# A change to a kernel

A Trainium2 kernel in raw Bass. Each change is traced through the code before it is run; then its result is given, and at the end why.

## The inputs

From the reference program:

~~~python
D_MODEL = 1024
BATCH = 1
SEQ = 256
DEPTH = 2
DEC_BATCH = 1
DEC_SEQ = 1024
PAST_LEN = 256
GRID_W = 64
N_HEADS = 16
HEAD_DIM = D_MODEL // N_HEADS
WIN_H = 8
WIN_W = 16
Q_BW = WIN_W
KEY_BW = 2 * WIN_W
CTX_QBLOCK = 128
D_FF = ((8 * D_MODEL // 3 + 255) // 256) * 256
N_BANDS = 16
PE_DIM = 1 + 2 * N_BANDS
FILT_W = 64
MOD_SHIFT = 0.05
DECAY_MIN = math.log(1e2) / 1.5
DECAY_MAX = math.log(1e2) / 0.3
N_HY = (DEPTH + 1) // 2
N_NA = DEPTH // 2
ALPHA = (2 * DEPTH) ** 0.25
BETA = (8 * DEPTH) ** -0.25
LN_EPS = 1e-5
kernel_name = "hyena_natten_deepnorm_dit_step"
_drawn_inputs = setup_inputs
def setup_inputs(seed: int = 0) -> dict:
    key = jax.random.key(seed)
    ks = iter(jax.random.split(key, 40))
    f32 = jnp.float32
    def nrm(shape, scale):
        return jax.random.normal(next(ks), shape, f32) * scale
    D = D_MODEL
    return {
        "x_prompt": nrm((BATCH, SEQ, D), 1.0),
        "x_sample": nrm((DEC_BATCH, DEC_SEQ, D), 1.0),
        "cache_k": nrm((DEC_BATCH, N_NA, N_HEADS, PAST_LEN, HEAD_DIM), 1.0),
        "cache_v": nrm((DEC_BATCH, N_NA, N_HEADS, PAST_LEN, HEAD_DIM), 1.0),
        "c": nrm((DEC_BATCH, D), 1.0),
        "c_ctx": nrm((D,), 1.0),
        "ada_w": nrm((DEPTH, D, 6 * D), 0.5 * D ** -0.5),
        "ada_b": nrm((DEPTH, 6 * D), 0.02),
        "ln1_g": 1.0 + nrm((DEPTH, D), 0.02),
        "ln1_b": nrm((DEPTH, D), 0.02),
        "ln2_g": 1.0 + nrm((DEPTH, D), 0.02),
        "ln2_b": nrm((DEPTH, D), 0.02),
        "ffn_w_in": nrm((DEPTH, D, 2 * D_FF), D ** -0.5),
        "ffn_w_out": nrm((DEPTH, D_FF, D), BETA * D_FF ** -0.5),
        "hy_w_in": nrm((N_HY, D, 3 * D), D ** -0.5),
        "hy_sconv_w": nrm((N_HY, 3, 3 * D), 3 ** -0.5),
        "hy_sconv_b": nrm((N_HY, 3 * D), 0.02),
        "hy_pe_w1": nrm((N_HY, PE_DIM, FILT_W), PE_DIM ** -0.5),
        "hy_pe_b1": nrm((N_HY, FILT_W), 0.02),
        "hy_pe_w2": nrm((N_HY, FILT_W, FILT_W), FILT_W ** -0.5),
        "hy_pe_b2": nrm((N_HY, FILT_W), 0.02),
        "hy_pe_w3": nrm((N_HY, FILT_W, 2 * D), FILT_W ** -0.5),
        "hy_sin_freq": 1.0 + nrm((N_HY, 2, FILT_W), 0.1),
        "hy_decay": jax.random.uniform(next(ks), (N_HY, 2 * D), f32, DECAY_MIN, DECAY_MAX),
        "hy_bias": nrm((N_HY, D), 1.0),
        "hy_w_out": nrm((N_HY, D, D), BETA * D ** -0.5),
        "na_w_qkv": nrm((N_NA, D, 3 * D), D ** -0.5),
        "na_rpb": nrm((N_NA, N_HEADS, 2 * WIN_H - 1, 2 * WIN_W - 1), 0.1),
        "na_w_out": nrm((N_NA, D, D), BETA * D ** -0.5),
    }
def setup_inputs(seed=0):
    import zlib
    import numpy as np
    out = dict(_drawn_inputs(seed))
    spreads = {}
    factors = {'cache_k': 8.0, 'cache_v': 7.547, 'na_rpb': 64.0}
    for name, (base, spread) in spreads.items():
        noise = np.random.default_rng([zlib.crc32(name.encode()), seed]).standard_normal(out[name].shape)
        drawn = base * np.exp(spread * noise) if base else spread * noise
        out[name] = __import__('jax').numpy.asarray(drawn.astype(out[name].dtype))
    for name, factor in factors.items():
        out[name] = (out[name] * factor).astype(out[name].dtype)
    return out
~~~

## The kernel

This version passes the check below. Parts that the changes do not touch are left out, as marked.

~~~python
import concourse.bass as bass
from concourse import mybir
from collections import namedtuple
from contextlib import ExitStack
import math
import numpy as np
F32 = mybir.dt.float32
F32R = mybir.dt.float32r
BF16 = mybir.dt.bfloat16
ALU = mybir.AluOpType
ACT = mybir.ActivationFunctionType
AX = mybir.AxisListType
D = 1024
KT = D // 128
LS, LP = 1024, 256
TOK = LS + LP
CHUNKS = ((0, 512), (512, 1024), (1024, TOK))
PARTS = ((0, LS), (LS, TOK))
DFF = 2816
FC = DFF // 256
NH, HD = 16, 64
# ... lines 22 to 29 left out
RPB_H, RPB_W = 23, 63
# ... lines 31 to 37 left out
def hyena_natten_step(nc, t):
    ctx = ExitStack()
    with ctx:
        names = [0]
        def sb(name, shape, dt=F32, where=ctx):
            names[0] += 1
            return where.enter_context(nc.sbuf_tensor(f"{name}_{names[0]}", shape, dt))
        def sem(name, where=ctx):
            names[0] += 1
            if where is ctx:
                return ctx.enter_context(nc.semaphore(f"{name}_{names[0]}"))
            handle = nc.alloc_semaphore(f"{name}_{names[0]}")
            stage_sems.append(handle)
            return handle
# ... lines 52 to 63 left out
        conv_p = par[:, 0:96].rearrange("p (t n) -> p t n", n=4)
# ... lines 65 to 82 left out
        x0_d = dram("x0_d", (KT, 128, TOK))
# ... lines 84 to 90 left out
        w_loaded = [sem("w_loaded0"), sem("w_loaded1")]
        w_hi, w_split, w_used = sem("w_hi"), sem("w_split"), sem("w_used")
        v_out = [sem("v_out0"), sem("v_out1")]
        def at(c, i=None, n=0):
            return c if i is None or n == 0 else i * n + c
        def load_entry(sp, c, src, i=None, n=0, width=1024):
            if c >= 2:
                sp.wait_ge(w_split, at(c - 1, i, n))
            sp.dma_start(raw[:, c % 2, 0:width], src).then_inc(w_loaded[c % 2], 16)
        def split_hi(act, c, i=None, n=0, width=1024, used=None):
            s = c % 2
            act.wait_ge(w_loaded[s], at(16 * (c // 2) + 16, i, 8 * n))
            if used is not None:
                act.wait_ge(w_used, used)
            elif c >= 2:
                act.wait_ge(w_used, at(c - 1, i, n))
            act.activation(wh[:, s, 0:width], raw[:, s, 0:width], ACT.Copy).then_inc(w_hi, 1)
# ... lines 108 to 112 left out
        def products(pe, c, blocks, chunks, start=True, stop=True):
            for c0, c1 in chunks:
                for b, (blk, xh, xl, out) in enumerate(blocks):
                    for term, (w, x) in enumerate(((wh, xh), (wh, xl), (wl, xh))):
                        last = pe.matmul(out[:, c0:c1], w[:, c % 2, blk * 128:blk * 128 + 128], x[:, c0:c1],
                                         start=start and b == 0 and term == 0,
                                         stop=stop and b == len(blocks) - 1 and term == 2)
            return last
# ... lines 121 to 124 left out
        def modulation(dve, done, layer, sc, sh, ln):
            m0 = layer * 48
            scale, shift = mod[:, m0 + sc * 8:m0 + sc * 8 + 8, :], mod[:, m0 + sh * 8:m0 + sh * 8 + 8, :]
            dve.tensor_scalar(aff[:, 0, :, :], scale, 1.0, None, ALU.add).then_inc(done, 1)
            dve.wait_ge(done, 1)
            if ln is None:
                dve.tensor_copy(aff[:, 1, :, :], shift).then_inc(done, 4)
            else:
                g = ln_p[:, ln, :].unsqueeze(2).to_broadcast([128, 8, 2])
                b = ln_p[:, ln + 1, :].unsqueeze(2).to_broadcast([128, 8, 2])
                dve.tensor_tensor(aff[:, 1, :, :], aff[:, 0, :, :], b, ALU.mult).then_inc(done, 1)
                dve.wait_ge(done, 2)
                dve.tensor_tensor(aff[:, 1, :, :], aff[:, 1, :, :], shift, ALU.add).then_inc(done, 1)
                dve.tensor_tensor(aff[:, 0, :, :], aff[:, 0, :, :], g, ALU.mult).then_inc(done, 1)
                dve.tensor_scalar(axs[:, :, :], ln_p[:, ln:ln + 2, :], ALPHA, None, ALU.mult).then_inc(done, 1)
# ... lines 140 to 145 stand in the diff
            sb("arena_f", [128, 25600], F32, st)
            def place(name, at_byte, shape, dt=F32):
                return nc.alloc_sbuf_tensor_at(f"{name}_f", shape, dt, offset=at_byte).ap()
# ... lines 149 to 154 left out
            feats, arg, cyc, hd, hd2 = [place(n, base_a + 5120 * b, [p, TOK])
                                        for b, (n, p) in enumerate((("feats", PE_DIM), ("arg", 128), ("cyc", 128),
# ... lines 157 to 161 left out
            w3h, w3l = [[place(f"{n}{b}", gaps[2 * v + b], [128, 2, 256], F32R) for b in range(2)]
                        for v, n in enumerate(("w3_hi", "w3_lo"))]
# ... lines 164 to 174 left out
            za = place("za", REST, [128, TOK])
            zb = place("zb", REST + 5120, [128, TOK])
            cb = place("silu_c", REST + 10240, [128, 2, 1024])
            acc_a = place("ada_acc", REST + 18432, [128, 24, 2])
# ... lines 179 to 186 stand in the diff
                sem(n, st) for n in ("m_in", "c_in", "cv_in", "ng_in", "mlp_mm", "arg_ok", "dve_s", "silc_ok", "sin_ok", "hs_hi", "hs_ok",
                                     "w3_hi", "w3_ok", "zero")]
            er_in = [sem(f"er_in{b}", st) for b in range(2)]
            er_ok = sem("er_ok", st)
            f_w = [sem(f"f_w{b}", st) for b in range(2)]
            g_out = [sem(f"g_out{b}", st) for b in range(2)]
            ag_in = [sem(f"ag_in{b}", st) for b in range(E_PE)]
            x_in = [sem(f"x_in{k}", st) for k in range(KT)]
            dec_ok, pe_k, win_ok, ker_ok, pq_v, pq_p, ph_ok, pl_ok, dft, odd_ok, spec_ev, pe_c, mod_ok = [
                sem(n, st) for n in ("dec_ok", "pe_k", "win_ok", "ker_ok", "pq_v", "pq_p", "ph_ok", "pl_ok", "dft", "odd_ok",
                                 "spec_ev", "pe_c", "mod_ok")]
            coef, xh_ok, xm_ok, xl_p, xl_v = [sem(n, st) for n in ("coef", "xh_ok", "xm_ok", "xl_p", "xl_v")]
            z_ok, conv, cst, s_ok, fold, tr, th_ok, tl_ok, s_out, x0_out, a_in, cb_in, cb_ok, ad_ok = [
                sem(n, st) for n in ("z_ok", "conv", "cst", "s_ok", "fold", "tr", "th_ok", "tl_ok", "s_out", "x0_out",
                                 "a_in", "cb_in", "cb_ok", "ad_ok")]
# ... lines 202 to 207 stand in the diff
            def made_pq(eng, g):
                if g < PQ_DVE:
                    eng.wait_ge(pq_v, g + 1)
                else:
                    eng.wait_ge(pq_p, g + 1 - PQ_DVE)
            def bank(s):
                return pg[0][:, s % 3 * 512:s % 3 * 512 + 512]
            def gbank(g):
                return pg[1][:, g % 2 * 512:g % 2 * 512 + 512]
            def basis_part(j, hl):
                return bas[j // 5][:, j % 5, hl, :]
            def made_in(s):
                q, j = s // 10, s % 10
# ... lines 221 to 226 stand in the diff
                return xs[k // 4][:, k % 4, hl, :]
            def x_done(eng, k):
                eng.wait_ge((xl_p, xl_v)[k % 2], k // 2 + 1)
            X_AFTER = {1: (0,), 2: (1,), 4: (2,), 5: (3,), 7: (4,), 9: (5, 6, 7)}
            @block.sync
            def _(sp):
                for dst, src in ((feats[:, :], t["feats"]), (w1[:, :], t["pe_w1"]), (fcol[:, :], t["fcol"]),
                                 (w2[:, :], t["pe_w2"])):
                    sp.dma_start(dst, src).then_inc(m_in, 16)
# ... lines 236 to 257 left out
                for dst, src in ((par[:, :], t["par"]), (ident[:, :], t["ident"])):
                    sp.dma_start(dst, src).then_inc(c_in, 16)
                load_entry(sp, 2, wsrc(2))
                load_entry(sp, 3, wsrc(3))
                for s in range(40):
# ... lines 263 to 282 left out
                    sp.wait_ge(spec_ev, 1 + s + 1)
                    a = j // 2
                    for side, tile in enumerate((a, 4 + (a ^ 1)) if j < 8 else (8, 9)):
# ... lines 286 to 288 left out
                    if s == 28:
                        sp.wait_ge(er_ok, 2 * (16 - E_PE))
                        load_entry(sp, ei, wsrc(ei))
                        load_entry(sp, ei + 1, wsrc(ei + 1))
                for b in range(2):
                    sp.wait_ge(g_out[b], 640)
                sp.sem_inc(x0_out, 1)
# ... lines 296 to 301 left out
                load_ada(1)
                for i in range(4):
                    for cc in range(2):
# ... lines 305 to 323 stand in the diff
                pool.memset(eps[:, :], EPS)
                def basis_lo(j):
                    w = basis_width(j)
# ... lines 327 to 333 left out
                def pq_make(g):
# ... lines 335 to 338 left out
                    pool.tensor_tensor(pq[:, g % 2, 0, :], win[:, g % 2, 0, :], win[:, g % 2, 1, :], ALU.add)
# ... lines 340 to 383 left out
            def _(act):
# ... lines 385 to 399 left out
                def window(g):
                    if g >= 2:
                        made_pq(act, g - 2)
                    act.activation(win[:, g % 2, :, :], dec[:, g // 10 % 2, :, :], ACT.Exp,
                                   scale=negt[:, g % 10:g % 10 + 1]).then_inc(win_ok, 1)
# ... lines 405 to 411 left out
                def odd_half(s):
                    act.wait_ge(dft, s + 1)
                    if s >= 2:
                        act.wait_ge(spec_ev, 1 + s - 1)
                    act.activation(odd[s % 2], bank(s)[:, 256:512], ACT.Copy).then_inc(odd_ok, 1)
                def x_high(k):
# ... lines 418 to 422 left out
                    for p, (p0, p1) in enumerate(PARTS):
                        ins = act.activation(xk(k, 0)[:, p0:p1], xr[k // 4][:, k % 4, 1, p0:p1], ACT.Identity,
                                             scale=aff[:, 0, k, p:p + 1], bias=aff[:, 1, k, p:p + 1])
                    ins.then_inc(xh_ok, 1)
# ... lines 427 to 455 left out
                for s in range(40):
# ... lines 457 to 469 left out
                    if q == 3 and j < 2:
                        split_hi(act, ei + j)
# ... lines 472 to 475 left out
                def high(i, cc, r):
                    b0, b1, src = TR[r]
                    act.wait_ge(tr, 1 + i * 6 + (3 * cc + r + 1))
                    act.activation(t_h[:, b0:b1, slice(i * 256 + 128 * cc, i * 256 + 128 * cc + 128)],
                                   src[:, 0:128 * (b1 - b0)].rearrange("p (b c) -> p b c", c=128),
                                   ACT.Copy).then_inc(th_ok, 1)
                for i in range(4):
# ... lines 483 to 492 stand in the diff
                                dst = za
                            elif role == 1:
                                act.wait_ge(x0_out, 1 + i * 32 + 16 * cc)
                                dst = zb
                            else:
                                act.wait_ge(s_out, i * 32 + (16 * cc + 16))
# ... lines 499 to 507 stand in the diff
                def phase(layer, h):
                    n, p = 2 * layer + h, (FILT, 128)[layer]
                    c0, c1 = HALVES[h]
# ... lines 511 to 514 left out
                    dve.tensor_scalar(a, ps_mlp[h][0:p, 0:640], fcol[0:p, layer:layer + 1],
                                      fcol[0:p, layer + 2:layer + 3], ALU.add, ALU.mult).then_inc(dve_s, 1)
                    dve.wait_ge(dve_s, 5 * n + 1)
                    dve.tensor_scalar(c, a, 1.0 / (2 * math.pi), MAGIC, ALU.mult, ALU.add).then_inc(dve_s, 1)
# ... lines 519 to 521 left out
                    dve.scalar_tensor_tensor(a, c, -TWO_PI_HI, a, ALU.mult, ALU.add).then_inc(dve_s, 1)
                    dve.wait_ge(dve_s, 5 * n + 4)
                    dve.scalar_tensor_tensor(a, c, -TWO_PI_LO, a, ALU.mult, ALU.add).then_inc(dve_s, 1)
# ... lines 525 to 529 left out
                dve.sem_inc(spec_ev, 1)
                dve.sem_inc(conv, 1)
                dve.sem_inc(tl_ok, 1)
                def generate(g):
# ... lines 534 to 536 left out
                    if g % 10 in (0, 8):
                        dve.scalar_tensor_tensor(ker, ker, 0.05, gbank(g), ALU.add, ALU.mult).then_inc(zero, 1)
                        dve.wait_ge(zero, g // 10 * 2 + g % 10 // 8 + 1)
                        dve.memset(win[0:1, g % 2, 1, :], 0.0).then_inc(ker_ok, 1)
                    else:
                        dve.scalar_tensor_tensor(ker, ker, 0.05, gbank(g), ALU.add, ALU.mult).then_inc(ker_ok, 1)
# ... lines 543 to 550 left out
                def early_row(n):
# ... lines 552 to 558 left out
                    dve.tensor_tensor_reduce(out=pta[:, :], in0=raw[:, r % 2, :], in1=cb[:, q, :], scale=1.0, scalar=0.0,
                                             op0=ALU.mult, op1=ALU.add, accum_out=acc_e[:, r, q:q + 1]).then_inc(er_ok, 1)
                def combine(s):
# ... lines 562 to 567 left out
                    if j % 2 == 0:
                        ins = dve.tensor_tensor(gout[:, s % 2, 1, :], even, odd[s % 2], ALU.subtract)
                    else:
                        ins = dve.scalar_tensor_tensor(gout[:, s % 2, 1, :], even, -1.0, odd[s % 2], ALU.mult, ALU.add)
                    ins.then_inc(spec_ev, 1)
                def x_low(k):
                    dve.wait_ge(xh_ok, k + 1)
                    r = xr[k // 4][:, k % 4, 1, :]
                    for p, (p0, p1) in enumerate(PARTS):
                        ins = dve.tensor_scalar(r[:, p0:p1], r[:, p0:p1], aff[:, 0, k, p:p + 1], aff[:, 1, k, p:p + 1],
                                                ALU.mult, ALU.add)
                    ins.then_inc(xm_ok, 1)
                    if k % 2:
                        dve.wait_ge(xm_ok, k + 1)
                        dve.tensor_tensor(xk(k, 1), r, xk(k, 0).bitcast(F32), ALU.subtract).then_inc(xl_v, 1)
                for g in range(10):
                    generate(g)
                for s in range(40):
# ... lines 586 to 590 left out
                    if s == ROWS_AT[-1] + 1:
# ... lines 592 to 596 left out
                        dve.tensor_tensor(mod[:, E_PE:16, :], acc_e[:, :, :],
                                          adab[:, E_PE:16].unsqueeze(2).to_broadcast([128, 16 - E_PE, 2]),
                                          ALU.add).then_inc(mod_ok, 1)
# ... lines 600 to 605 left out
                def low(i, cc, r):
                    b0, b1, src = TR[r]
                    dve.wait_ge(th_ok, i * 6 + (3 * cc + r + 1))
                    cs = slice(i * 256 + 128 * cc, i * 256 + 128 * cc + 128)
                    dve.tensor_tensor(t_l[:, b0:b1, cs], src[:, 0:128 * (b1 - b0)].rearrange("p (b c) -> p b c", c=128),
                                      t_h[:, b0:b1, cs].bitcast(F32), ALU.subtract).then_inc(tl_ok, 1)
                def ada_rows(tiles):
                    for n in tiles:
# ... lines 614 to 616 left out
                        for q in range(2):
                            if n or q:
                                dve.wait_ge(ad_ok, 2 * n + q)
                            dve.tensor_tensor_reduce(out=junk, in0=awr[n % 2], in1=cb[:, q, :].rearrange("p (a k) -> p a k", k=128),
                                                     scale=1.0, scalar=0.0, op0=ALU.mult, op1=ALU.add,
                                                     accum_out=acc_a[:, n, q:q + 1]).then_inc(ad_ok, 1)
                for i in range(4):
# ... lines 624 to 633 stand in the diff
                                ins = dve.scalar_tensor_tensor(z[:, p0 + 1:p1], src[:, p0:p1 - 1], w[:, 0, 0:1],
                                                               z[:, p0 + 1:p1], ALU.mult, ALU.add)
                            ins.then_inc(cst, 1)
                            dve.wait_ge(cst, i * 6 + (j + 1))
                            for n, (p0, p1) in enumerate(PARTS):
                                ins = dve.scalar_tensor_tensor(z[:, p0:p1 - 1], src[:, p0 + 1:p1], w[:, 0, 2:3],
                                                               z[:, p0:p1 - 1], ALU.mult, ALU.add)
                            ins.then_inc(conv, 1)
                            if role == 1:
                                dve.wait_ge(conv, 1 + i * 6 + (j + 1))
                                dve.tensor_tensor(zb[:, :], zb[:, :], za[:, :], ALU.mult).then_inc(s_ok, 1)
                                dve.wait_ge(s_ok, i * 2 + (cc + 1))
                                for p0, p1 in PARTS:
                                    h = (p1 - p0) // 2
                                    back = zb[:, p1 - 1:p0 + h - 1:-1]
                                    dve.tensor_tensor(za[:, p0:p0 + h], zb[:, p0:p0 + h], back, ALU.add)
                                    ins = dve.tensor_tensor(za[:, p0 + h:p1], zb[:, p0:p0 + h], back, ALU.subtract)
# ... lines 651 to 657 stand in the diff
                            dve.wait_ge(ad_ok, 48)
                            dve.tensor_tensor(mod[:, 16:40, :], acc_a[:, :, :],
                                              adab[:, 16:40].unsqueeze(2).to_broadcast([128, 24, 2]), ALU.add)
            @block.tensor
            def _(pe):
# ... lines 663 to 695 left out
                def transform(s):
# ... lines 697 to 703 left out
                    if s >= 3:
                        pe.wait_ge(spec_ev, 1 + s - 2)
# ... lines 706 to 708 left out
                    for side in range(2):
                        for k in range(ntaps):
                            blk = (side * ntaps + k) * 128
                            for term, (w, x) in enumerate(((wh_j, ph), (wh_j, pl), (wl_j, ph))):
# ... lines 713 to 727 left out
                    early_part(2 + g // 2, g % 2)
                for s in range(40):
                    for g in made_in(s):
# ... lines 731 to 737 stand in the diff
                    for b in range(b0, b1):
# ... lines 739 to 769 stand in the diff
        with stage() as st:
            base = (nc.sbuf_base + 31) // 32 * 32
            sb("arena_c", [128, 25600], F32, st)
            def place(name, at_byte, shape, dt=F32):
                return nc.alloc_sbuf_tensor_at(f"{name}_c", shape, dt, offset=base + at_byte).ap()
# ... lines 775 to 781 left out
            yt = place("yt", 94208, [128, TOK])
            an = place("anti", 99328, [128, 512])
            yc = nc.alloc_sbuf_tensor_at("y_ctx", [128, 4, 1024], F32, offset=base_a + 8192).ap()
# ... lines 785 to 791 stand in the diff
            x2_l = [nc.alloc_sbuf_tensor_at(f"w2_lo{j}", [128, 1024], F32R, offset=base_a + (75776, 0)[j]).ap() for j in range(2)]
            c_mm, ch_ok, cl_ok, l67_ok, y67_in, h67_ok = [
                sem(n, st) for n in ("c_mm", "ch_ok", "cl_ok", "l67_ok", "y67_in", "h67_ok")]
            g_in, y_out = [sem("g_in0", st), sem("g_in1", st)], [sem("y_out0", st), sem("y_out1", st)]
            pr_ok, y_ok, p_mm = sem("pr_ok", st), sem("y_ok", st), sem("p_mm", st)
            b_in, bh_ok, bl_ok, sx_in, an_ok, yp_ok, ya, yb2, g_ok, ah_ok, al_ok = [
                sem(n, st) for n in ("b_in", "bh_ok", "bl_ok", "sx_in", "an_ok", "yp_ok", "ya", "yb", "g_ok", "ah_ok", "al_ok")]
            sx_in = [sx_in, sem("sx_in1", st)]
            block = st.enter_context(nc.Block())
# ... lines 801 to 815 left out
            def _(sp):
                def load_y(n):
# ... lines 818 to 822 left out
                    src = y_d[n % 2, 0:w // 128, :, n // 2 * 128:n // 2 * 128 + 128].rearrange("f p n -> p f n")
                    sp.dma_start(raw[:, c % 2, 0:w].rearrange("p (f n) -> p f n", n=128), src).then_inc(w_loaded[c % 2], 16)
                def load_inverse(n):
                    if n:
                        sp.wait_ge(bl_ok, n)
                    src = t["inv"][n // 2, :, 1024 * (n % 2):1024 * (n % 2) + 1024] if n < 8 else t["inv_p"]
                    sp.dma_start(ist[:, :], src).then_inc(b_in, 16)
# ... lines 830 to 835 stand in the diff
                            sp.wait_ge(y_out[hf], 32 * 6)
                        load_y(0)
                        load_y(1)
# ... lines 839 to 854 left out
                for c in range(8):
# ... lines 856 to 858 left out
                    sp.dma_start(sx[:, c % 2, TOK:2 * TOK], x0_d[c, :, :]).then_inc(sx_in[c % 2], 16)
# ... lines 860 to 863 left out
            def _(pool):
                def add(f, hf):
# ... lines 866 to 875 left out
                add(8, 0)
                split_lo(pool, e0 + 1, width=768)
                add(8, 1)
                add(9, 0)
                add(9, 1)
# ... lines 881 to 885 left out
            def _(act):
# ... lines 887 to 893 left out
                def inverse_high(f):
                    act.wait_ge(b_in, 16 * f + 16)
                    act.activation(piece(ib_h, f), raw_piece(), ACT.Copy).then_inc(bh_ok, 1)
# ... lines 897 to 902 stand in the diff
                load_spectrum(8, 0)
                load_spectrum(8, 1)
                split_hi(act, e0, width=768)
                load_spectrum(9, 0)
                split_hi(act, e0 + 1, width=768)
# ... lines 908 to 916 left out
                for c in range(8):
# ... lines 918 to 923 left out
                    if c >= 2:
                        split_hi(act, e0 + 2 * c + 3)
                    if c:
                        act.wait_ge(al_ok, c)
                    else:
                        split_hi(act, e0 + 4, used=e0 + 1)
                        split_hi(act, e0 + 5, used=e0 + 2)
                        act.wait_ge(c_mm, 1)
                    act.activation(yt[:, LS:TOK], pc[:, 256 * c:256 * c + 256], ACT.Copy).then_inc(yp_ok, 1)
                    if 1 <= c < 7:
                        split_hi(act, e0 + 2 * c + 4)
                    act.wait_ge(g_ok, c + 1)
# ... lines 936 to 941 stand in the diff
                    else:
                        dve.wait_ge(w_used, ef0 + min(f, 8) + 1)
                    for hf in range(2):
                        c0, c1 = hf * 512, hf * 512 + 512
                        p, m = pf[f % 2][:, c0:c1], pf[f % 2][:, 1024 + c0:1024 + c1]
# ... lines 947 to 952 left out
                        dve.tensor_tensor(y[0], p, gsl[:, hf, 0, :], ALU.mult)
                        dve.tensor_tensor(pr[:, hf, 0, :], m, gsl[:, hf, 1, :], ALU.mult)
                        dve.tensor_tensor(y[1], m, gsl[:, hf, 0, :], ALU.mult)
                        dve.tensor_tensor(pr[:, hf, 1, :], p, gsl[:, hf, 1, :], ALU.mult).then_inc(pr_ok, 1)
# ... lines 957 to 969 left out
                for c in range(8):
# ... lines 971 to 975 left out
                    dve.tensor_tensor(yt[:, 0:512], pi[c % 2][0], an[:, :], ALU.add)
# ... lines 977 to 980 left out
                    dve.scalar_tensor_tensor(yt[:, :], sx[:, c % 2, 0:TOK], hb_p[:, c:c + 1],
                                             yt[:, :], ALU.mult, ALU.add).then_inc(yb2, 1)
                    dve.wait_ge(yb2, c + 1)
                    dve.tensor_tensor(yt[:, :], yt[:, :], sx[:, c % 2, TOK:2 * TOK], ALU.mult).then_inc(g_ok, 1)
                    dve.wait_ge(g_ok, c + 1)
                    dve.wait_ge(ah_ok, c + 1)
                    dve.tensor_tensor(a_l[:, c, :], yt[:, :], a_h[:, c, :].bitcast(F32), ALU.subtract).then_inc(al_ok, 1)
            @block.tensor
# ... lines 989 to 994 stand in the diff
                        for pm in range(2):
                            first = 4 * ((pm + f) % 2)
                            last = products(pe, ef0 + f, [
                                (4 * pm + k, t_h[:, first + k, :], t_l[:, first + k, :],
                                 pf[f % 2][:, pm * 1024:pm * 1024 + 1024]) for k in range(4)], ((0, 512), (512, 1024)))
                    else:
                        for ab in range(2):
                            if ab:
                                pe.wait_ge(pr_ok, 16)
                            for pm in range(2):
                                last = products(pe, ef0 + 8, [
                                    (4 * ab + 2 * pm + k, t_h[:, 8 + k, :], t_l[:, 8 + k, :],
                                     pf[ab][:, pm * 1024:pm * 1024 + 1024]) for k in range(2)], ((0, 512), (512, 1024)))
# ... lines 1008 to 1010 left out
                def second(j):
                    for f in range(8):
                        u = 2 * f + (f + j) % 2
                        blk = slice(128 * f, 128 * f + 128)
                        for term, (w, x) in enumerate(((x2_h[:, j, :], ib_h), (x2_h[:, j, :], ib_l), (x2_l[j], ib_h))):
# ... lines 1016 to 1039 left out
                for c in range(1, 8):
                    for j in range(2):
# ... lines 1042 to 1048 left out
                        if c == 1 and j == 1:
                            pe.wait_ge(bl_ok, 9)
                            pe.wait_ge(pr_ok, 20)
                            pe.wait_ge(cl_ok, 4)
# ... lines 1053 to 1058 stand in the diff
        ORDER = (2, 0, 1)
        shared = []
        def first_att(place):
# ... lines 1062 to 1074 left out
        def load_bias(sp, bias, pair, hh, done):
            for r in range(8):
                table = t["rpb"][pair * 2 + hh, :]
                src = bass.AP(table.tensor, table.offset + ((r + 1) * RPB_W - 15), [[1, 16], [1, 16 * RPB_W]])
                sp.dma_start(bias[16 * r:16 * r + 16, hh, :, :].rearrange("p a b -> p (a b)"), src).then_inc(done, 16)
        def qkv_parts(st, e0, place, pg, px, n2, y_out):
# ... lines 1081 to 1085 left out
            c_in, z_out = [[sem(f"{n}{j}", st) for j in range(2)] for n in ("c_in", "z_out")]
            ch_ok, cl_ok, c_out, zf_ok, zh_ok, zl_ok, v_mm, vh_ok, vl_ok, vf_ok = [
                sem(n, st) for n in ("ch_ok", "cl_ok", "c_out", "zf_ok", "zh_ok", "zl_ok", "v_mm", "vh_ok", "vl_ok", "vf_ok")]
            q_e, k_e, b_e, ms_in, ms_ok = [sem(n, st) for n in ("q_e", "k_e", "b_e", "ms_in", "ms_ok")]
# ... lines 1090 to 1094 left out
            def qkv_sp(sp):
                def cache_in(n):
                    if n < 2:
                        src = t["cache_kt"][8 * n:8 * n + 8, :, :].rearrange("(a h) d k -> (h d) a k", h=2)
                        dst = zf[:, n, 0:1024].rearrange("p (a k) -> p a k", k=256)
                    else:
                        src = t["cache_v"][4 * n - 8:4 * n - 4, :, :, :].rearrange("a k b d -> k a (b d)")
                        dst = zf[:, n - 2, 0:1024].rearrange("p (a k) -> p a k", k=256)
                    sp.dma_start(dst, src).then_inc(c_in[n % 2], 16)
# ... lines 1104 to 1146 left out
                q0, k0, mask, bias = att
# ... lines 1148 to 1184 left out
            def qkv_act(act):
# ... lines 1186 to 1191 left out
                def tile(i, j, kind):
# ... lines 1193 to 1199 left out
                    act.activation(zf[:, j, :], pg[j][:, 0:TOK], ACT.Copy,
                                   scale=1.0 if kind else -HD ** -0.5).then_inc(zf_ok, 1)
# ... lines 1202 to 1268 left out
            def qkv_pe(pe):
# ... lines 1270 to 1284 left out
                with pe.Fori(0, 7) as i:
                    for j in range(2):
                        pe.wait_ge(w_split, i * 2 + (e0 + j + 3))
                        pe.wait_ge(zf_ok, i * 2 + (j + 1))
                        products(pe, e0 + j, [(k, a_h[:, k, :], a_l[:, k, :], pg[j]) for k in range(KT)],
                                 CHUNKS).then_inc(w_used, 1)
# ... lines 1291 to 1306 left out
        def stage_rest(layer, e0):
# ... lines 1308 to 1310 left out
            with stage() as st:
# ... lines 1312 to 1314 left out
                def place(name, at_byte, shape, dt=F32):
                    return nc.alloc_sbuf_tensor_at(f"{name}_l{layer}", shape, dt, offset=base + at_byte).ap()
# ... lines 1317 to 1337 left out
                pg = [st.enter_context(nc.psum_tensor(f"ps_r{layer}{g}", [128, 1536], F32)) for g in range(2)]
                px = st.enter_context(nc.psum_tensor(f"ps_x{layer}", [128, 1024], F32))
                x_in = [sem(f"x_in{k}", st) for k in range(KT)]
                xs_ok, coef1, coef2, xa_ok, y_out = [sem(n, st) for n in ("xs_ok", "coef1", "coef2", "xa_ok", "y_out")]
                silu, gated, hh_ok, hl_ok, out_mm, out_ok = [
                    sem(n, st) for n in ("silu", "gated", "hh_ok", "hl_ok", "out_mm", "out_ok")]
                hl_e, stat_e = sem("hl_e", st), sem("stat_e", st)
                cb_in, cb_ok, aw_in, ad_ok, aw_in2, ad_ok2, md_ok, md_r = [
                    sem(n, st) for n in ("cb_in", "cb_ok", "aw_in", "ad_ok", "aw_in2", "ad_ok2", "md_ok", "md_r")]
# ... lines 1347 to 1356 left out
                def chunk(ln, ci):
# ... lines 1358 to 1380 left out
                def _(sp):
                    src = t["x"] if layer == 0 else x_d
# ... lines 1383 to 1442 left out
                def _(pe):
                    def stat(ln, ci):
# ... lines 1445 to 1453 left out
                        for v, s in enumerate((s1, s2)):
                            for n in range(tiles):
                                o = 512 + 2 * (v * tiles + n)
                                ins = pe.matmul(small[:, o:o + 2], s[:, c0 + 128 * n:c0 + 128 * n + 128], meanw[:, 0:2],
# ... lines 1458 to 1580 left out
                def _(act):
# ... lines 1582 to 1594 left out
                    def modulate(ln, ci, ks):
                        c0, c1 = CHUNKS[chunk(ln, ci)]
                        p = int(c0 >= LS)
                        for k in ks:
                            q = 8 * ci + k
                            act.wait_ge(ln.xn, q + 1)
                            act.activation(a_h[:, k, c0:c1], xt[:, k, c0:c1], ACT.Identity,
                                           scale=aff[:, 0, k, p:p + 1], bias=aff[:, 1, k, p:p + 1]).then_inc(ln.hi, 1)
                            if q >= 2:
                                act.wait_ge(ln.lo, q - 1)
                            act.activation((xm if ln is n1 else xm_e)[:, q % 2, 0:c1 - c0], xt[:, k, c0:c1], ACT.Identity,
                                           scale=aff[:, 0, k, p:p + 1], bias=aff[:, 1, k, p:p + 1]).then_inc(ln.xm_ok, 1)
                    def final(ci, ks):
                        c0, c1 = CHUNKS[order2[ci]]
                        for k in ks:
                            act.wait_ge(n2.xn, 8 * ci + k + 1)
                            act.activation(xt[:, k, c0:c1], xt[:, k, c0:c1], ACT.Identity, scale=ln_p[:, 4 * layer + 2, k:k + 1],
                                           bias=ln_p[:, 4 * layer + 3, k:k + 1]).then_inc(xa_ok, 1)
                    for k in range(KT):
# ... lines 1614 to 1616 left out
                        else:
                            act.activation(xt[:, k, :], xt[:, k, :], ACT.Identity, scale=axs[:, 0, k:k + 1],
                                           bias=axs[:, 1, k:k + 1]).then_inc(xs_ok, 1)
# ... lines 1620 to 1651 left out
                    def step_in(i, e, r):
                        for k in range(2):
# ... lines 1654 to 1667 left out
                            if r is None:
                                for n in range(4 * k, 4 * k + 4):
                                    act.activation(xt[:, n, :], xt[:, n, :], ACT.Identity, scale=axs[:, 0, n:n + 1],
                                                   bias=axs[:, 1, n:n + 1]).then_inc(xa_ok, 1)
# ... lines 1672 to 1702 left out
                def _(pool):
# ... lines 1704 to 1713 left out
                    def low(ln, ci, ks):
                        c0, c1 = CHUNKS[chunk(ln, ci)]
                        for k in ks:
                            q = 8 * ci + k
                            pool.wait_ge(ln.hi, q + 1)
                            pool.wait_ge(ln.xm_ok, q + 1)
                            pool.tensor_tensor(a_l[:, k, c0:c1], (xm if ln is n1 else xm_e)[:, q % 2, 0:c1 - c0], a_h[:, k, c0:c1].bitcast(F32),
                                               ALU.subtract).then_inc(ln.lo, 1)
# ... lines 1722 to 1778 left out
                def _(dve):
# ... lines 1780 to 1909 left out
                    def step_out(i, e, r):
# ... lines 1911 to 1914 left out
                        for m in range(8):
# ... lines 1916 to 1919 left out
                            gate = mod[:, layer * 48 + G2 * 8 + m, :]
                            dve.wait_ge(out_ok, at(8 + 8 * i + m - 7, r, 16))
                            for p, (p0, p1) in enumerate(PARTS):
                                ins = dve.scalar_tensor_tensor(xt[:, m, p0:p1], pg[m % 2][:, p0:p1], gate[:, p:p + 1],
# ... lines 1924 to 1953 left out
        with stage() as st:
# ... lines 1955 to 1958 left out
            def place(name, at_byte, shape, dt=F32):
                return nc.alloc_sbuf_tensor_at(names_of(name), shape, dt, offset=base + at_byte).ap()
# ... lines 1961 to 1966 left out
            q0, k0, mask, bias = shared[0]
# ... lines 1968 to 1976 left out
            bm_ok, turn, turn_v = [sem(n, st) for n in ("bm_ok", "turn", "turn_v")]
# ... lines 1978 to 2061 left out
            def _(pe):
# ... lines 2063 to 2082 left out
                def turn(dst, u, b):
                    return pe.transpose(dst, pb[:, u % U % 4, 128 * b:128 * b + 128], ident[:, :])
# ... lines 2085 to 2293 left out
    conv = np.concatenate([g["hy_sconv_w"][0], g["hy_sconv_b"]], 0).reshape(4, 3, 8, 128)[:, [1, 2, 0]]
    conv = conv.transpose(3, 2, 1, 0).reshape(128, 96)
# ... lines 2296 to 2401 left out
~~~

## The check

Each version is built for the chip and then run in the instruction-level simulator with its race detector on. The run must end, and the outputs must be finite and agree with the reference within bounds. A version can fail by a data race, a semaphore race, a deadlock, NaN or inf, wrong values, a read of memory that it has not written, or a refusal by the build. The simulator fills memory that was never written with NaN and refuses most reads of bytes that still belong to an earlier tile.

## Change 1, to the kernel above

~~~diff
--- before.py
+++ after.py
@@ -140,6 +140,8 @@
             dve.wait_ge(done, 5)
         e0 = 0
         t_h, t_l = [x[:, :, :].rearrange("p k t -> p (k t)").rearrange("p (n d) -> p n d", n=10) for x in (a_h, a_l)]
+        psum = ExitStack()
+        banks = psum.enter_context(nc.psum_tensor("ps_front", [128, 4096], F32))
         with stage() as st:
             ei = E_FILT
             base = (nc.sbuf_base + 31) // 32 * 32
@@ -179,8 +181,7 @@
             tail = [place(f"t_tail{b}", base_a + 40960 * b, [128, 10, D]) for b in range(2)]
             awr = [tail[b][:, 0:8, 896:1024] for b in range(2)]
             junk = tail[0][:, 0:8, 768:896]
-            pg = [st.enter_context(nc.psum_tensor(f"ps_in{g}", [128, 1536], F32)) for g in range(2)]
-            pta = st.enter_context(nc.psum_tensor("ps_tr", [128, 1024], F32))
+            pg, pta = [banks[:, 1536 * g:1536 * g + 1536] for g in range(2)], banks[:, 3072:4096]
             pt, pa = pta[:, 0:512], pta[:, 512:1024]
             pe_ad = pg[1][:, 1024:1024 + 2 * E_PE]
             m_in, c_in, cv_in, ng_in, mlp_mm, arg_ok, dve_s, silc_ok, sin_ok, hs_hi, hs_ok, w3_hi, w3_ok, zero = [
@@ -202,6 +203,9 @@
             a_in = [a_in, sem("a_in1", st)]
             block = st.enter_context(nc.Block())
             TR = ((0, 4, pt), (4, 8, pa), (8, 10, pt))
+            LAST = (3, 1)
+            def before(i, cc):
+                return (i, 0) if cc else (i - 1, 1)
             HALVES = ((0, 640), (640, TOK))
             ps_mlp = (pg[0], pta)
             ROWS_AT = range(9, 9 + 2 * (16 - E_PE))
@@ -221,6 +225,8 @@
                 if q == 3 or j > 7:
                     return ()
                 return range(10 * q + 10 if j == 0 else 10 * q + j + 12, 10 * q + j + 13)
+            def pin(j):
+                return pg[(j + 1) % 2]
             def basis_width(j):
                 return 1024 if j < 8 else 256
             def xk(k, hl):
@@ -305,19 +311,20 @@
                         for role in range(3):
                             j = 3 * cc + role
                             load_entry(sp, ei + 2 + j, wsrc(i * 6 + (ei + 2 + j)), i, 6)
-                            if i < 3 and role == 0:
+                            if i < 3 and role == 1:
                                 load_ada(8 * i + 4 * cc + 2)
                                 load_ada(8 * i + 4 * cc + 3)
                             if role == 2:
                                 sp.wait_ge(s_ok, i * 2 + (cc + 1))
                                 sp.dma_start(s_d[i * 2 + cc, :, :], zb[:, :]).then_inc(s_out, 16)
-                        sp.wait_ge(conv, 1 + i * 6 + (3 * cc + 3))
-                        sp.dma_start(x0_d[i * 2 + cc, :, :], zb[:, :]).then_inc(x0_out, 16)
+                        if (i, cc) != LAST:
+                            sp.wait_ge(conv, 1 + i * 6 + (3 * cc + 3))
+                            sp.dma_start(x0_d[i * 2 + cc, :, :], zb[:, :]).then_inc(x0_out, 16)
                         if 8 * i + 4 * cc + 4 < 24:
                             load_ada(8 * i + 4 * cc + 4)
                             load_ada(8 * i + 4 * cc + 5)
                 sp.wait_ge(s_out, 128)
-                sp.wait_ge(x0_out, 1 + 128)
+                sp.wait_ge(x0_out, 1 + 112)
             @block.gpsimd
             def _(pool):
                 pool.memset(meanw[:, :], 1.0 / D)
@@ -483,10 +490,14 @@
                     for cc in range(2):
                         for role in range(3):
                             j = 3 * cc + role
-                            if role == 2:
-                                high(i, cc, 0)
-                                high(i, cc, 1)
-                            split_hi(act, ei + 2 + j, i, 6)
+                            if role == 0 and i + cc:
+                                for r in range(3):
+                                    high(*before(i, cc), r)
+                            if role == 2 and (i, cc) == LAST:
+                                for r in range(3):
+                                    high(i, cc, r)
+                                split_hi(act, ei + 2 + j, i, 6)
+                                break
                             act.wait_ge(w_used, i * 6 + (ei + j + 1))
                             if role == 0:
                                 act.wait_ge(tr, 1 + i * 6 + 3 * cc)
@@ -499,9 +510,9 @@
                                 act.wait_ge(fold, i * 2 + (cc + 1))
                                 dst = zb
                             tile = conv_p[:, i * 6 + j:i * 6 + j + 1, :]
-                            act.activation(dst[:, :], pg[j % 2][:, 0:TOK], ACT.Identity,
+                            act.activation(dst[:, :], pin(j)[:, 0:TOK], ACT.Identity,
                                            scale=tile[:, 0, 1:2], bias=tile[:, 0, 3:4]).then_inc(z_ok, 1)
-                        high(i, cc, 2)
+                            split_hi(act, ei + 2 + j, i, 6)
             @block.vector
             def _(dve):
                 dve.wait_ge(m_in, 64)
@@ -624,10 +635,14 @@
                     for cc in range(2):
                         for role in range(3):
                             j = 3 * cc + role
-                            if role == 2:
-                                low(i, cc, 0)
-                                low(i, cc, 1)
-                            z, src = (za, zb, zb)[role], pg[j % 2]
+                            if role == 0 and i + cc:
+                                for r in range(3):
+                                    low(*before(i, cc), r)
+                            if role == 2 and (i, cc) == LAST:
+                                for r in range(3):
+                                    low(i, cc, r)
+                                break
+                            z, src = (za, zb, zb)[role], pin(j)
                             w = conv_p[:, i * 6 + j:i * 6 + j + 1, :]
                             dve.wait_ge(z_ok, i * 6 + (j + 1))
                             for n, (p0, p1) in enumerate(PARTS):
@@ -651,7 +666,6 @@
                                 ins.then_inc(fold, 1)
                             if i < 3 and role == 0:
                                 ada_rows(range(8 * i + 4 * cc, 8 * i + 4 * cc + 2))
-                        low(i, cc, 2)
                         if i < 3:
                             ada_rows(range(8 * i + 4 * cc + 2, 8 * i + 4 * cc + 4))
                         if i == 3 and cc == 0:
@@ -731,7 +745,6 @@
                         taps(g)
                     transform(s)
                 pe.sem_inc(tr, 1)
-                pe.wait_ge(spec_ev, 41)
                 pe.wait_ge(mod_ok, 1)
                 def transposes(r):
                     b0, b1, dst = TR[r]
@@ -739,31 +752,41 @@
                         last = pe.transpose(dst[:, (b - b0) * 128:(b - b0) * 128 + 128], za[:, b * 128:b * 128 + 128],
                                             ident[:, :])
                     last.then_inc(tr, 1)
+                def turn(i, cc, n):
+                    if n == 1:
+                        pe.wait_ge(fold, i * 2 + (cc + 1))
+                        pe.wait_ge(tl_ok, 1 + i * 6 + 3 * cc)
+                        transposes(0)
+                        transposes(1)
+                    else:
+                        pe.wait_ge(tl_ok, 1 + i * 6 + (3 * cc + 1))
+                        transposes(2)
                 for i in range(4):
                     for cc in range(2):
                         for role in range(3):
                             j = 3 * cc + role
                             pe.wait_ge(w_split, i * 6 + (ei + j + 1))
+                            if i == 0 and j == 1:
+                                pe.wait_ge(spec_ev, 41)
                             if i * 6 + j >= 2:
                                 pe.wait_ge(conv, 1 + i * 6 + (j - 1))
                             if i == 0 and j == 0:
                                 for k in range(KT):
                                     x_done(pe, k)
-                                    last = products(pe, ei + j, [(k, xk(k, 0), xk(k, 1), pg[j % 2])], CHUNKS,
+                                    last = products(pe, ei + j, [(k, xk(k, 0), xk(k, 1), pin(j))], CHUNKS,
                                                     k == 0, k == KT - 1)
                             else:
-                                for chunk in CHUNKS:
+                                for n, chunk in enumerate(CHUNKS):
+                                    if role == 0 and n:
+                                        turn(*before(i, cc), n)
+                                    if role == 2 and n == 2 and (i, cc) == LAST:
+                                        turn(i, cc, 1)
                                     for k in range(KT):
-                                        if role == 2 and chunk is CHUNKS[2] and k == 3:
-                                            pe.wait_ge(fold, i * 2 + (cc + 1))
-                                            pe.wait_ge(tl_ok, 1 + i * 6 + 3 * cc)
-                                            transposes(0)
-                                            transposes(1)
-                                        last = products(pe, ei + j, [(k, xk(k, 0), xk(k, 1), pg[j % 2])], (chunk,),
+                                        if role == 2 and n == 2 and k == 6 and (i, cc) == LAST:
+                                            turn(i, cc, 2)
+                                        last = products(pe, ei + j, [(k, xk(k, 0), xk(k, 1), pin(j))], (chunk,),
                                                         k == 0, k == KT - 1)
                             last.then_inc(w_used, 1)
-                        pe.wait_ge(tl_ok, 1 + i * 6 + (3 * cc + 1))
-                        transposes(2)
         e0 = E_FILT + E_IN
         ef0, e0 = e0, e0 + E_FWD
         w0 = e0
@@ -785,7 +808,9 @@
             yc_l = nc.alloc_sbuf_tensor_at("y_ctx_lo", [128, 4, 1024], F32R, offset=base_a + 24576).ap()
             yc_h = nc.alloc_sbuf_tensor_at("y_ctx_hi", [128, 4, 1024], F32R, offset=base_a + 49152).ap()
             y67 = nc.alloc_sbuf_tensor_at("y_raw67", [128, 2, 256], F32, offset=base_a + 65536).ap()
-            pf = [st.enter_context(nc.psum_tensor(f"ps_fw{g}", [128, 2048], F32)) for g in range(2)]
+            pf = [banks[:, 2048:4096], banks[:, 0:2048]]
+            gate = place("x0_gate", 26624, [128, TOK])
+            z_ok, cst, conv, x0_out = [sem(n, st) for n in ("z_ok", "cst", "conv", "x0_out")]
             pi = [[pf[0][:, 512 * g + 1024 * j:512 * g + 1024 * j + 512] for j in range(2)] for g in range(2)]
             pc = pf[1]
             x2_h = nc.alloc_sbuf_tensor_at("w2_hi", [128, 2, 1024], F32R, offset=base_a + 67584).ap()
@@ -830,6 +855,8 @@
                 load_inverse(0)
                 load_entry(sp, ef0 + 2, wsrc(ef0 + 2))
                 load_entry(sp, ef0 + 3, wsrc(ef0 + 3))
+                sp.wait_ge(conv, 1)
+                sp.dma_start(x0_d[7, :, :], gate[:, :]).then_inc(x0_out, 16)
                 for f in range(8):
                     if f == 7:
                         for hf in range(2):
@@ -897,6 +924,11 @@
                 for f in range(8):
                     load_spectrum(f, 0)
                     load_spectrum(f, 1)
+                    if f == 0:
+                        act.activation(gate[:, :], pf[1][:, 0:TOK], ACT.Identity, scale=conv_p[:, 23, 1:2],
+                                       bias=conv_p[:, 23, 3:4]).then_inc(z_ok, 1)
+                    if f == 6:
+                        act.wait_ge(x0_out, 16)
                     if f < 7:
                         split_hi(act, ef0 + 2 + f)
                     inverse_high(f)
@@ -936,6 +968,16 @@
                     act.activation(a_h[:, c, :], yt[:, :], ACT.Copy).then_inc(ah_ok, 1)
             @block.vector
             def _(dve):
+                dve.wait_ge(z_ok, 1)
+                for p0, p1 in PARTS:
+                    ins = dve.scalar_tensor_tensor(gate[:, p0 + 1:p1], pf[1][:, p0:p1 - 1], conv_p[:, 23, 0:1],
+                                                   gate[:, p0 + 1:p1], ALU.mult, ALU.add)
+                ins.then_inc(cst, 1)
+                dve.wait_ge(cst, 1)
+                for p0, p1 in PARTS:
+                    ins = dve.scalar_tensor_tensor(gate[:, p0:p1 - 1], pf[1][:, p0 + 1:p1], conv_p[:, 23, 2:3],
+                                                   gate[:, p0:p1 - 1], ALU.mult, ALU.add)
+                ins.then_inc(conv, 1)
                 for f in range(10):
                     if f == 8:
                         dve.wait_ge(p_mm, 1)
@@ -989,6 +1031,8 @@
             def _(pe):
                 for f in range(9):
                     pe.wait_ge(w_split, ef0 + f + 1)
+                    if f == 1:
+                        pe.wait_ge(conv, 1)
                     if f >= 2:
                         pe.wait_ge(pr_ok, 2 * f - 2)
                     if f < 8:
@@ -1053,6 +1097,7 @@
                             for n in range(8):
                                 last = context(n)
                             last.then_inc(c_mm, 1)
+        psum.close()
         e0 += E_INV
         wsh = E_INV
         NORM = namedtuple("NORM", "units ends prod acc sq s2_ok s1_ok stat cst sd rc dg bc xc xn hi xm_ok lo")
~~~

### Trace

1. The hunks, in order.
 - `banks` `[128, 4096]` F32 is opened before the first stage, as all eight PSUM banks.
 - `pg` and `pta` become slices of it: pg[0] banks 0-2, pg[1] banks 3-5, pta banks 6-7.
 - `LAST`, `before` and `pin(j)` are new; `pin` swaps the parity of pg.
 - SP: mid-pass `load_ada` moves to role 1, the x0 DMA is skipped for (3,1), and the final wait becomes 1+112.
 - ACT: `high` is deferred to the next role 0, `split_hi` follows the evacuation, and LAST role 2 has no evacuation.
 - DVE: `low` is deferred likewise, and LAST role 2 has no convolution.
 - PE: the `spec_ev` 41 wait moves to j=1, and `turn` places the transposes.
 - Stage 2: `pf` is views of `banks`. `gate` and four semaphores are new. The last x0 unit is finished by ACT, DVE and SP, with waits on PE (f=1) and ACT (f=6). `psum.close()` follows.

2. PSUM layout. 4096 fp32 is 16 KiB, the whole of PSUM, which is also what 1536+1536+1024 and 2048+2048 took. Every slice starts on a 512-column bank edge. Unit 23 has j=5, so `pin(5)` is pg[(6)%2] = pg[0], columns 0 to 1279 of `banks`. `pf[1]` is `banks[:, 0:2048]`, so `pf[1][:, 0:TOK]` names the same bytes in the same tensor. The view closes.

3. Does swapping parity break alternation? j=0..5 gives pg[1],pg[0],pg[1],pg[0],pg[1],pg[0], and six units per trip keeps it alternating. The guard `conv >= 1+i*6+(j-1)` covers unit u-2: unit 6 waits for 6, which is the start value 1 plus units 0..4. It closes.

4. First unit without `spec_ev` 41. Unit 0 writes pg[1], banks 3-5, while `bank(s)` lies in pg[0]. pg[1] was used by `gbank` and `pe_ad`. The gbank reads produce `ker`, which feeds pq and the transforms that PE has already waited for. `pe_ad` feeds the modulation behind `x_done`, and `mod_ok` is still waited for. Unit 1, the first to write pg[0], waits for 41.
 ACT now writes `za` after w_used of unit 0 only. `X_AFTER` puts x 5, 6, 7 at j=9, so `x_done(7)` follows DVE work around s=39. Whether `za` shares bytes with the last `combine` operands is in left-out placement lines, so nothing printed shows a conflict.

5. Deferred transposes, (0,1). PE runs unit 3 chunk 0, then `turn(0,0,1)`: fold >= 1, tl_ok >= 1 (the start value), and tr goes to 3. Chunk 1 follows, then `turn(0,0,2)` waits tl_ok >= 2. ACT at role 0 runs high r=0 (tr >= 2), DVE runs low r=0 (th_ok >= 1), and tl_ok becomes 2. ACT reaches this after the unit 2 evacuation and does not need w_used of unit 3, so there is no cycle. PE then transposes r=2 into pt, which low r=0 has released, while pa is in another bank.
 Middle trip (2,0), before=(1,1): the turn waits fold 4 and tl_ok 1+6+3=10, which is all lows through (1,0), done in DVE's role 0 of (1,1). It closes.

6. Is `za` overwritten before a deferred transpose reads it? ACT role 0 waits `tr >= 1+i*6+3*cc`. For (0,1) this is 4, all three of (0,0). DVE changes za only after `z_ok`. It closes.

7. `split_hi` order. `split_hi(ei+2+j)` waits for w_used i*6+ei+j+1, the same value the evacuation waits for. PE unit u needs the split made in ACT's unit u-2, so unit 3's split exists before ACT blocks in `high` at role 0 of (0,1). SP's load of entry u+2 waits only for the split of entry u. No cycle.

8. `load_ada` at role 1. It loads rows 2 and 3 of the pass, after DVE has used rows 0 and 1 in role 0. DVE role 0 now needs low(before), thus PE's turns in unit 3cc, thus entries already split. SP has issued the entry load for role 1 before blocking. Rows 2 and 3 are consumed after role 2. The awr and junk columns are 896-1023 and 768-895 of the tails. Rows end at pass (2,1), and high(3,0) and high(3,1) come after it. It closes.

9. The last trip. PE unit 23 runs chunks 0 and 1. `turn(3,1,1)` then waits fold 8 (DVE role 1) and tl_ok 22 (low of (3,0) done in role 0). At k=6, `turn(3,1,2)` waits tl_ok 23. ACT role 2 goes straight to `high` with tr 23, and DVE role 2 goes to `low`, so 23 arrives. These transposes write banks 6-7 while chunk 2 accumulates in bank 2, so the written-bits cleared there are not those of the open group.
 ACT's final split waits for w_used ei+24, the last product, after all highs. The `break` skips only evacuation and convolution. x0_out totals 1+7*16 = 113 and s_out is 8*16 = 128, both matching the waits; ACT's last x0_out wait is 1+96+16 = 113.

10. The tail in stage 2. ACT issues spectrum loads 0, then reads banks 0-2 with `conv_p[:, 23, 1:2]`, a [128,1] operand; 23 is 3*6+5. DVE waits z_ok, applies both taps with cst 1 between them, and increments conv. The formulas equal the old role 2 ones with `w[:, 0, n]`. ACT and DVE may both read PSUM, and DVE starts there after z_ok, so no bank is shared at once. PE's f=0 writes pf[0], banks 4-7. PE's f=1, which writes banks 0-3, waits conv 1. The Trainium skill's page on PSUM asks for guarding by bank, and these waits do that.

11. Deadlock there? SP waits conv before its loop, after the loads of ef0+2 and ef0+3, whose guards w_split ef0+1 and ef0+2 were met in stage 1. ACT's evacuation precedes its first `split_hi`, and DVE's taps precede its loop. None depends on f=1. ACT's x0_out wait at f=6 follows SP's already issued DMA. It closes.

12. DRAM order for x0_d[7]. Its reader is SP at c=7. The chain is x0_out 16, then ACT f=6, then later splits, PE products and DVE's g_ok of earlier c, which frees the sx slot. Any such slot guard carries the order, though the guard at lines 856-858 is left out.

13. `gate` bytes 26624 to 31743 of the arena. If the inverse pieces of 4 KiB start at 0, piece 6 covers 24576-28671, which fits the wait at f=6 before `inverse_high(6)`; pieces 0-5 end at 24576. The actual placements (lines 775-781) are left out. `load_spectrum(6)` is issued before the wait, and its slots are not printed either. No printed line overlaps.

14. `psum.close()` comes after the inverse block, and the next PSUM tensors are opened in later stages. Rebinding `conv`, `z_ok` and `gate` is local to blocks traced afterwards.

15. Weighing. No printed line gives a fault. The riskiest new access is the read of banks 0-2 across the stage boundary, closed by `pe.wait_ge(conv, 1)` at f=1 and by pf[0] being banks 4-7. What remains is unseen aliasing of `gate` and of the earlier `za` write, which would appear as a race. The forecast is a pass.

Verdict before the run: it passes the check (chance of passing: 80 in 100).

### Result

The version passed the check. It also gave the right result on a Trainium2 chip.

## Why change 1 passed

A near version read memory that it had not written, or went out of bounds:

~~~text
RuntimeError: Attempt to read data for psum tensor ps_fw0 (id: 4) accessed memory that's potentially conflicting with
  - ps_in0 (line 182, 
~~~

From that version to this one:

~~~diff
--- before.py
+++ after.py
@@ -141,4 +141,6 @@
         e0 = 0
         t_h, t_l = [x[:, :, :].rearrange("p k t -> p (k t)").rearrange("p (n d) -> p n d", n=10) for x in (a_h, a_l)]
+        psum = ExitStack()
+        banks = psum.enter_context(nc.psum_tensor("ps_front", [128, 4096], F32))
         with stage() as st:
             ei = E_FILT
@@ -180,6 +182,5 @@
             awr = [tail[b][:, 0:8, 896:1024] for b in range(2)]
             junk = tail[0][:, 0:8, 768:896]
-            pg = [st.enter_context(nc.psum_tensor(f"ps_in{g}", [128, 1536], F32)) for g in range(2)]
-            pta = st.enter_context(nc.psum_tensor("ps_tr", [128, 1024], F32))
+            pg, pta = [banks[:, 1536 * g:1536 * g + 1536] for g in range(2)], banks[:, 3072:4096]
             pt, pa = pta[:, 0:512], pta[:, 512:1024]
             pe_ad = pg[1][:, 1024:1024 + 2 * E_PE]
@@ -808,5 +809,5 @@
             yc_h = nc.alloc_sbuf_tensor_at("y_ctx_hi", [128, 4, 1024], F32R, offset=base_a + 49152).ap()
             y67 = nc.alloc_sbuf_tensor_at("y_raw67", [128, 2, 256], F32, offset=base_a + 65536).ap()
-            pf = [st.enter_context(nc.psum_tensor(f"ps_fw{g}", [128, 2048], F32)) for g in range(2)][::-1]
+            pf = [banks[:, 2048:4096], banks[:, 0:2048]]
             gate = place("x0_gate", 26624, [128, TOK])
             z_ok, cst, conv, x0_out = [sem(n, st) for n in ("z_ok", "cst", "conv", "x0_out")]
@@ -1097,4 +1098,5 @@
                                 last = context(n)
                             last.then_inc(c_mm, 1)
+        psum.close()
         e0 += E_INV
         wsh = E_INV
~~~

The risk is the handover of the last unit between stages. With `(i, cc) == LAST`, ACT skips role 2's evacuation and DVE its convolution there, so PE's products for unit 23 stay in `pin(5)` = `pg[0]`, columns 0 to 1279. The next block evacuates them: `act.activation(gate[:, :], pf[1][:, 0:TOK]`, then DVE's two taps.

What keeps this readable is one tensor open over both stages: `banks = psum.enter_context(...)`, with `pg` sliced from it and `pf = [banks[:, 2048:4096], banks[:, 0:2048]]`. Writer and reader name the same columns of `ps_front`.

The near version opened `ps_in{g}` in the first stage and `ps_fw{g}` in the second, reversed by `[::-1]`, so `pf[1]` was `ps_fw0`. Its message refuses a read of `ps_fw0` that conflicts with `ps_in0`. The reader is likely the `gate` activation, the first printed read of `pf[1]`; the message as printed names no instruction. The deciding rule is the check's: most reads of bytes that still belong to an earlier tile are refused. Whether the near version would compute correctly on a chip was not run.

Overwriting is prevented separately. PE's f = 0 writes `pf[0]`, banks 4 to 7; f = 1 would write banks 0 to 3 and first waits `pe.wait_ge(conv, 1)`. The Trainium skill's PSUM page asks for guarding by bank.

The trace in hindsight. The forecast was right. Step 2 decided it: `pf[1][:, 0:TOK]` names "the same bytes in the same tensor", exactly what the near version lacked. Step 10 closed the bank order. Step 15 credits the `conv` wait and bank choice alone and leaves the shared tensor out of its closing reason.

Step 4's "after w_used of unit 0 only" leaves out role 0's `act.wait_ge(tr, 1 + i * 6 + 3 * cc)`. In the first pass that is tr >= 1, met by `pe.sem_inc(tr, 1)`, which PE issues before the products of unit 0, so it adds no order and the step's conclusion stands.

Steps 4 (placement of `za`), 12 (the `sx` guard) and 13 (the bytes around `gate`, with an assumed 4 KiB layout) rested on left-out lines. The simulator pass settles those doubts for the checker; the chip run shows only a right result.

To carry over. When a change leaves a PSUM result to be read in a later stage, check that writer and reader use one allocation open across both, not two tensors on the same bytes, and that the next writer of those banks waits for the last reader.
